# A change to a kernel

A Trainium2 kernel in raw Bass. Each change is traced through the code before it is run; then its result is given, and at the end why.

## The inputs

From the reference program:

~~~python
D_MODEL = 1024
BATCH = 1
SEQ = 512
DEPTH = 1
D_MIX = D_MODEL
ATTN_HEAD_DIM = 64
ATTN_HEADS = (D_MIX // 2) // ATTN_HEAD_DIM
ATTN_KV_HEADS = 2
ATTN_WIDTH = ATTN_HEADS * ATTN_HEAD_DIM
ATTN_KV_WIDTH = ATTN_KV_HEADS * ATTN_HEAD_DIM
WINDOW = 128
BLOCK = 128
ROPE_THETA = 10000.0
GLA_HEADS = 4
GLA_WIDTH = D_MIX - ATTN_WIDTH
GLA_DV = GLA_WIDTH // GLA_HEADS
GLA_DK = GLA_DV // 2
GLA_QK_WIDTH = GLA_HEADS * GLA_DK
GLA_GATE_RANK = 16
GLA_GATE_TAU = 16.0
GLA_CHUNK = 64
D_FF = 2816
PLE_DIM = 256
EPS = 1e-6
IN_SIZES = (ATTN_WIDTH, ATTN_KV_WIDTH, ATTN_KV_WIDTH,
            GLA_QK_WIDTH, GLA_QK_WIDTH, GLA_WIDTH, GLA_GATE_RANK, GLA_WIDTH)
D_IN = sum(IN_SIZES)
DEPTH_2 = 2
MEM_LEN = 256
BLOCK_Q = 128
CONV_W = 3
CONV_CH = D_MODEL // 2
DIFF_HEADS = 4
DIFF_HEAD_DIM = 64
DIFF_V_DIM = 2 * DIFF_HEAD_DIM
DIFF_QK = DIFF_HEADS * 2 * DIFF_HEAD_DIM
DIFF_WIDTH = DIFF_HEADS * DIFF_V_DIM
EVEN_IN = 3 * CONV_CH + 2 * DIFF_QK + DIFF_WIDTH
SB_HEADS = 16
def setup_inputs(seed=0):
    out = dict(first_inputs(seed))
    for name, value in second_inputs(seed + 1).items():
        if name != "x":
            out[name + "_2"] = value
    return out
def setup_inputs(seed=0):
    import zlib
    import numpy as np
    out = dict(_drawn_inputs(seed))
    spreads = {}
    factors = {'q_norm': 8.0,
     'k_norm': 7.386,
     'attn_sinks': 8.0,
     'ple_gate_norm': 4.704,
     'norm_xattn_2': 8.0,
     'norm_mem_2': 8.0,
     'norm_ffn_2': 3.997,
     'even_q_gain_2': 7.149,
     'even_k_gain_2': 7.4,
     'even_subln_2': 6.174,
     'x_q_gain_2': 8.0,
     'x_k_gain_2': 8.0}
    for name, (base, spread) in spreads.items():
        noise = np.random.default_rng([zlib.crc32(name.encode()), seed]).standard_normal(out[name].shape)
        drawn = base * np.exp(spread * noise) if base else spread * noise
        out[name] = __import__('jax').numpy.asarray(drawn.astype(out[name].dtype))
    for name, factor in factors.items():
        out[name] = (out[name] * factor).astype(out[name].dtype)
    return out
~~~

## The kernel

This version passes the check below. Parts that the changes do not touch are left out, as marked.

~~~python
from contextlib import ExitStack
import concourse.bass as bass
import numpy as np
from concourse import mybir
P = 128
SEQ = 512
D = 1024
KT = D // P
DFF = 2816
FT = DFF // P
EPS = 1e-6
NEG = -1e30
TILES = 16
SLAB = TILES * P
NB = SEQ // P
# ... lines 16 to 50 left out
SLIDE_ITEMS = [(t, b) for t in range(4) for b in range(NB)]
DIFF_ITEMS = [(h, b) for h in range(4) for b in range(NB)]
CROSS_ITEMS = [(h, half) for h in range(4) for half in range(2)]
# ... lines 54 to 58 left out
CROSS_BESIDE = [("keys", 1), ("values", 1), ("keys", 2), ("keys", 3), ("half", 2), ("half", 2), ("half", 3), ("half", 3)]
# ... lines 60 to 64 left out
LEVELS = 7
# ... lines 66 to 75 left out
MASKED = 4
# ... lines 77 to 95 left out
    def done(self, sem):
        k = sem.name
        self.n[k] = self.n.get(k, 0) + 1
        self.eng.wait_ge(sem, self.i * self.per.get(k, 0) + self.n[k])
# ... lines 100 to 107 left out
def build(nc, wstream, gains, conv_w, lam_in, base, rope, later, gla_masks, alibi, gate_up,
          x_in, p_in, mem_in, out):
    ctx = ExitStack()
    with ctx:
        def sb(name, shape, dt=FP32, scope=ctx):
            return scope.enter_context(nc.sbuf_tensor(name, shape, dt))
# ... lines 114 to 134 left out
        sq = sb("sq", [P, 2, SEQ])
# ... lines 136 to 140 left out
            od_hi_even = sb("od_hi_even", [P, 2, FAR], FP32R, s)
        sums = sb("sums", [P, SEQ])
        tmp = sb("tmp", [P, SEQ])
        ident_r = sb("ident_r", [P, P], FP32R)
        neg_sinks = sb("neg_sinks", [P, 8])
        def gcol(name, k=0, n=1):
            return g_sb[:, GAIN[name] + k:GAIN[name] + k + n]
        with ExitStack() as s:
            h_hi = sb("h_hi", [P, 8, SEQ], FP32R, s)
            h_lo = sb("h_lo", [P, 8, SEQ], FP32R, s)
            sil = sb("sil", [P, 2, SEQ], FP32, s)
            with ExitStack() as t:
                conv_buf = sb("conv_buf", [P, 2, SEQ], FP32, t)
                u_buf = sb("u_buf", [P, 2, SEQ], FP32, t)
                cw = sb("cw", [P, FT, 2, 3], FP32, t)
                pl_p = sb("pl_p", [P, 2, SEQ], FP32, t)
            pl_e = sb("pl_e", [P, KT, SEQ], FP32, s)
            pl_hi = sb("pl_hi", [P, 2, SEQ], FP32R, s)
            pl_lo = sb("pl_lo", [P, 2, SEQ], FP32R, s)
        with ExitStack() as s:
            m1_gq = sb("m1_gq", [P, 2, SEQ], FP32, s)
            m1_gk = sb("m1_gk", [P, 2, SEQ], FP32, s)
            m1_gv = sb("m1_gv", [P, NB, SEQ], FP32, s)
            m1_gog = sb("m1_gog", [P, 4, SEQ], FP32, s)
            m1_b = sb("m1_b", [P, 2, SEQ], FP32, s)
            m1_q = sb("m1_q", [P, 4, SEQ], FP32, s)
            m1_la = sb("m1_la", [P, 2, SEQ], FP32, s)
            gl_end = sb("gl_end", [P, 2, NB], FP32, s)
# ... lines 169 to 185 stand in the diff
            ev_y = sb("ev_y", [P, 4, SEQ], FP32, s)
            ev_q = sb("ev_q", [P, 4, SEQ], FP32, s)
            ev_k = sb("ev_k", [P, 4, SEQ], FP32, s)
            ev_v = sb("ev_v", [P, NB, SEQ], FP32, s)
            ev_c = sb("ev_c", [P, 2, SEQ], FP32, s)
            ev_s = sb("ev_s", [P, 3, 2, SEQ], FP32, s)
            ev_pt = sb("ev_pt", [P, 2, SEQ], FP32, s)
            ev_bias = sb("ev_bias", [P, 4, SEQ], FP32R, s)
            ev_lam = sb("ev_lam", [P, 4, 64], FP32, s)
        with ExitStack() as s:
            cr_q = sb("cr_q", [P, KT, SEQ], FP32, s)
            with ExitStack() as t:
                cr_m = sb("cr_m", [P, KT, MEM], FP32, t)
            cr_s = sb("cr_s", [P, 2, 2, MEM], FP32, s)
            cr_pt = sb("cr_pt", [P, 2, 4 * P], FP32, s)
            cr_k = sb("cr_k", [P, KT, MEM], FP32, s)
            cr_mhi = sb("cr_mhi", [P, KT, MEM], FP32R, s)
            cr_mlo = sb("cr_mlo", [P, KT, MEM], FP32R, s)
            cr_v = sb("cr_v", [P, 2, D], FP32, s)
        with ExitStack() as s:
            od_q = sb("od_q", [P, KT, SEQ], FP32, s)
            od_k = sb("od_k", [P, KT, SEQ], FP32, s)
            od_v = sb("od_v", [P, NB, D], FP32, s)
            od_mask = sb("od_mask", [P, 3, P], FP32, s)
            od_later = sb("od_later", [P, 3, P], FP32R, s)
            od_a = sb("od_a", [P, 2, TRI], FP32, s)
        ps = ctx.enter_context(nc.psum_tensor("ps", [P, 8, SEQ], FP32))
        w_landed = [sem(f"w_landed{i}") for i in range(2)]
# ... lines 214 to 243 left out
        v_step = sem("v_step")
# ... lines 245 to 262 left out
        gl_x_ready = sem("gl_x_ready")
        gl_kend_ready = sem("gl_kend_ready")
        gl_c_ready = sem("gl_c_ready")
        gl_qk_ready = sem("gl_qk_ready")
        gl_p_ready = sem("gl_p_ready")
        gl_a_ready = sem("gl_a_ready")
        gl_kt_ready = sem("gl_kt_ready")
        gl_kn_ready = sem("gl_kn_ready")
# ... lines 271 to 292 left out
        a_made = sem("a_made")
        stick_ready = sem("stick_ready")
        o_read = sem("o_read")
        aux = {k: sem("landed_" + k) for k in
               ["m1_c", "gup", "gl_mask", "p", "bias", "lam", "mem0", "mem1", "taps0", "taps1", "od_mask"]}
        out_written = sem("out_written")
        SS = 4
        JOB_BANKS = [4, 7]
        def pair_of(c):
            if AT_MIX1 + MIX1_FIRST <= c < AT_MIX1 + MIX1_FIRST + 2:
                return 0
            if AT_MIX1 + MIX1_SLABS <= c < AT_MIX1 + MIX1_SLABS + DOWN:
                return [5, 0, 2, 5][c - AT_MIX1 - MIX1_SLABS]
            if AT_EVEN + EVEN_FIRST <= c < AT_EVEN + EVEN_SLABS:
                return 2
            if c == AT_EVEN + EVEN_SLABS:
                return 6
            return 2 * (c % 2)
        def acc(c, j):
            return ps[:, pair_of(c) + j, :]
        def acc_rows(c):
            b = pair_of(c)
            return ps[:, b:b + 2, :].rearrange("p b (r n) -> p (b r) n", r=2)
        def scores_of(it, j, w):
            return ps[:, 4 + 2 * (it % 2) + j, 0:w]
        def piece_of_slab(tile, q):
            n = KT // PIECES * P
            return tile.rearrange("p (j q n) -> p j q n", j=2, q=PIECES, n=n)[:, :, q, :]
# ... lines 321 to 326 stand in the diff
            return m1_c[:, 0:2 * SEQ].rearrange("p (t n) -> p t n", t=2)
        def keys_bank(at):
            return 2 * (at % 2)
        rs_emb = rs[:, 0, :]
        def emb_bank(o):
            b = pair_of(AT_EMB)
            return ps[:, [b, b + 1, 5, 6, 7][o % 5], :]
        def query_bank(job):
            return 6 + job % 2
        def unit_bank(u):
            return [4, 6, pair_of(AT_ODD + ODD_SLABS - 2)][u]
        def unit_z(u):
            return ps[:, unit_bank(u):unit_bank(u) + 2, 0:UNIT_COLUMNS[u]]
        def stick_bank(t):
            return pair_of(AT_ODD + ODD_SLABS - 1) + t % 2
        def unit_parts(t, u):
            at, w = UNIT_AT[u], UNIT_COLUMNS[u]
            if u == 0 and t % 2 == 0:
                tiles = (od_s_even, od_hi_even, od_lo_even)
            else:
                tiles = (od_s, od_hi, od_lo)
            return [tile[:, :, at:at + w] for tile in tiles]
        def head_sums():
            return ps[:, 4:6, 256:512]
        def spread(ap, n):
            return ap.unsqueeze(1).to_broadcast([ap.shape[0], n, ap.shape[1]])
        block = ctx.enter_context(nc.Block())
        @block.sync
# ... lines 355 to 388 left out
        def _(pe):
            n = {"op": 0, "h": 0, "sq": 0, "job": 0, "rot": 0, "it": 0, "xsq": 0, "norm": 0, "pair": 0}
# ... lines 391 to 395 left out
            def to_features(c, off=0, hi=op_hi, lo=op_lo, kt=KT, cols=SEQ, wait=None, last=False,
# ... lines 397 to 399 left out
                for k in range(kt):
# ... lines 401 to 407 left out
                    for j in range(2):
                        o, w = acc(c, j)[:, 0:cols], slice((j * kt + k) * P, (j * kt + k + 1) * P)
# ... lines 410 to 427 left out
            def sum_squares(tiles, mat=ones, cols=SEQ, bank=None):
# ... lines 429 to 431 left out
                for k in range(tiles):
                    pe.wait_ge(sq_ready, n["sq"] + 1)
                    mm_(ps[:, bank, 0:cols], mat, sq[:, n["sq"] % 2, 0:cols],
                        start=(k == 0), stop=(k == tiles - 1)).then_inc(sq_summed, 1)
                    n["sq"] += 1
# ... lines 437 to 451 left out
            def sum_pair():
# ... lines 453 to 455 left out
                mm_(ps[:, query_bank(n["job"]), :], ones, sq[:, n["sq"] % 2, :], start=True, stop=True
                    ).then_inc(sq_summed, 2)
                n["sq"] += 2
                n["job"] += 1
            def by_halves(c, kt, half, hi=h_hi, lo=h_lo, last=False):
                start_slab(c)
                for j in range(2):
                    for k in range(kt):
                        o, w = acc(c, j), slice((j * kt + k) * P, (j * kt + k + 1) * P)
# ... lines 465 to 469 left out
                    mm.then_inc(slab_done if j else half, 1)
            def embeddings(c):
                start_slab(c)
                pe.wait_ge(p_cut, 2)
                for o in range(KT):
                    if o >= 5:
                        pe.wait_ge(emb_kept, o - 4)
                    for k in range(2):
                        w = slice((o * 2 + k) * P, (o * 2 + k + 1) * P)
# ... lines 479 to 482 left out
            def mlp(at, emb=False):
                def up(c, off=0, wait=None, pieces=False):
                    to_features(c, off, wait=wait, pieces=pieces)
                def down(c, size, off, h, emb=False):
                    for d in range(DOWN):
                        if c + d == SLABS - 1:
                            by_halves(c + d, size, half_done)
                        else:
                            to_features(c + d, off, h_hi, h_lo, size, wait=(h_ready, h) if d == 0 else None)
# ... lines 492 to 515 left out
            def quarter_features(c, q, halves_first=False):
# ... lines 517 to 519 left out
                for k in range(KT // 2 * upper, KT // 2 * (upper + 1)):
                    w = slice((j * KT + k) * P, (j * KT + k + 1) * P)
# ... lines 522 to 528 left out
            def eighth_features(c, e):
# ... lines 530 to 532 left out
                for k in range(2 * (e % 4), 2 * (e % 4) + 2):
                    w = slice((j * KT + k) * P, (j * KT + k + 1) * P)
# ... lines 535 to 553 left out
            def attention(slabs, items, score_parts, p_blocks, outputs, turn_banks, between, scored=None):
                i0, N, T = n["it"], len(items), len(turn_banks)
                pe.wait_ge(rs_used, n["job"])
                for i in range(N + 3):
                    if i < N:
# ... lines 559 to 562 left out
                        parts = score_parts(i, *items[i])
                        for o, l, r, _ in parts:
                            mm_(o, l, r, start=True, stop=False, skip_group_check=True)
                        for o, _, _, bias in parts:
# ... lines 567 to 618 left out
            def slide_scores(i, t, b):
                lo = max(b - 1, 0) * P
                w = (b + 1) * P - lo
                return [(ps[:, 4 + 2 * (i % 2) + j, 0:w], m1_q[64 * j:64 * j + 64, t, b * P:(b + 1) * P],
                         m1_k[64 * j:64 * j + 64, lo:(b + 1) * P], m1_band[:, 2 * P - w:2 * P]) for j in range(2)]
            def slide_between(i):
                if i < len(SLIDE_ITEMS):
                    eighth_positions(AT_MIX1 + MIX1_FIRST + i // 8, i % 8)
                else:
                    eighth_features(AT_MIX1 + MIX1_FIRST + i // 8, i % 8)
            def slide_blocks(it, t, b):
                return [m1_s[:, it % 3, j, a * P:(a + 1) * P] for j in range(2) for a in range(2 if b else 1)]
            def slide_out(it, t, b):
                w = 2 if b else 1
                if b == 0 and t >= 1:
                    pe.wait_ge(slide_copied, t)
                for a in range(w):
                    for j in range(2):
                        mm = mm_(ps[64 * j:64 * j + 64, 3, b * P:(b + 1) * P],
                                 m1_v[:, b - w + 1 + a, 64 * j:64 * j + 64],
                                 m1_pt[:, it % 2, (j * w + a) * P:(j * w + a + 1) * P],
                                 start=(a == 0), stop=(a == w - 1))
                mm.then_inc(pv_ready, 1)
            pe.wait_ge(rot_read, n["rot"])
            pe.wait_ge(z_ready, 2)
            pe.wait_ge(ident_ready, 1)
            pe.wait_ge(band_ready, 1)
            attention(AT_MIX1 + MIX1_FIRST, SLIDE_ITEMS, slide_scores, slide_blocks, slide_out, [2],
                      slide_between)
# ... lines 648 to 654 stand in the diff
                    if 0 < l <= MASKED:
                        pe.wait_ge(gl_a_ready, 2 * (l - 1) + bp + 1)
                    elif l > MASKED:
                        pe.wait_ge(gl_c_ready, 2 * (l - 1 - MASKED) + bp + 1)
                    elif bp:
                        pe.wait_ge(gl_s_ready, NB - 1)
                    for b in range(2):
                        for t in range(2):
                            for j in range(2):
                                o = (2 * b + t) * P
                                at = slice((2 * bp + b) * P, (2 * bp + b + 1) * P)
                                mm = mm_(ps[:, 4 + 2 * bp + j, o:o + P], k[64 * j:64 * j + 64, t, at],
                                         q[64 * j:64 * j + 64, t, at], start=True, stop=True)
                    mm.then_inc(gl_p_ready, 1)
                for e in beside:
                    gl_fill(e)
            def gl_fill(e):
                eighth_features(AT_MIX1 + MIX1_FIRST + e // 8, e % 8)
            pe.wait_ge(gl_kend_ready, 1)
            for t in range(2):
                for b in range(NB - 1):
                    mm = nc.tensor.transpose(ps[:, 4 + t, b * P:(b + 1) * P], k_to_end()[:, t, b * P:(b + 1) * P], ident)
            mm.then_inc(gl_kt_ready, 1)
            gl_fill(19)
            pe.wait_ge(gl_kn_ready, 2)
            for b in range(NB - 1):
                for t in range(2):
# ... lines 682 to 688 stand in the diff
            gl_products(0, [21])
            for l in range(1, LEVELS + 1):
                gl_products(l, GL_FILL.get(l, []))
            pe.wait_ge(acc_free, AT_MIX1 + MIX1_SLABS + 2)
            for b in range(1, NB):
                for t in range(2):
                    for j in range(2):
                        h = 2 * t + j
                        mm_(ps[:, h, b * P:(b + 1) * P], gl_state[64 * j:64 * j + 64, b - 1, t, :],
                            rs[64 * j:64 * j + 64, t, b * P:(b + 1) * P], start=(b == 1), stop=False,
                            skip_group_check=True)
            for bp in range(2):
                pe.wait_ge(gl_c_ready, 2 * (LEVELS - MASKED) + bp + 1)
                for j in range(2):
                    for b in range(2):
                        for t in range(2):
                            h, blk = 2 * t + j, 2 * bp + b
                            mm = mm_(ps[:, h, blk * P:(blk + 1) * P], m1_gv[:, blk, h * P:(h + 1) * P],
                                     gl_a[:, bp, 4 * j + 2 * b + t, :], start=False, stop=(blk == NB - 1),
                                     skip_group_check=True)
            mm.then_inc(gl_o_ready, 1)
            def half_features(c, upper):
                for k in range(KT // 2 * upper, KT // 2 * (upper + 1)):
                    if not upper and c == AT_MIX1 + MIX1_SLABS:
                        if k:
                            sum_squares(1)
                        pe.wait_ge(op_ready, n["op"] + k + 1)
                    if upper:
                        pe.wait_ge(op_ready, n["op"] + k + 1)
                    for j in range(2):
                        o, w = acc(c, j), slice((j * KT + k) * P, (j * KT + k + 1) * P)
# ... lines 720 to 770 left out
            def out_tile(c, k, first=False, last=False):
                pe.wait_ge(op_ready, n["op"] + DIFF_OPERANDS.index(k) + 1)
                for j in range(2):
                    o, w = acc(c, j), slice((j * KT + k) * P, (j * KT + k + 1) * P)
# ... lines 775 to 779 left out
            def head_sum(h):
                pe.wait_ge(sq_ready, n["sq"] + 1)
                for j in range(2):
                    mm = mm_(head_sums()[:, j, :], ones, sq[:, n["sq"] % 2, j * 256:(j + 1) * 256],
                             start=True, stop=True, skip_group_check=True)
                mm.then_inc(sq_summed, 1)
                n["sq"] += 1
# ... lines 787 to 825 left out
            def cross(at, layer):
# ... lines 827 to 829 left out
                def project_keys(h):
# ... lines 831 to 836 left out
                    for k in range(KT):
                        if h == 0:
                            pe.wait_ge(mem_ready, KT * layer + k + 1)
                        for j in range(2):
                            o, w = ps[:, keys, j * MEM:(j + 1) * MEM], slice((j * KT + k) * P, (j * KT + k + 1) * P)
# ... lines 842 to 867 left out
                def out_part(j, tiles):
                    c = at + CROSS_SLABS
                    for k in tiles:
                        pe.wait_ge(op_ready, n["op"] + k + 1)
                        w = slice((j * KT + k) * P, (j * KT + k + 1) * P)
# ... lines 873 to 889 left out
                for i in range(N + 2):
                    if i < N:
                        h, half = CROSS_ITEMS[i]
                        if half == 0:
# ... lines 894 to 896 left out
                        for j in range(2):
                            at_q = slice((2 * half + j) * P, (2 * half + j + 1) * P)
# ... lines 899 to 926 left out
                    if i >= 2:
                        h, half = CROSS_ITEMS[i - 2]
# ... lines 929 to 932 left out
                        elif half == 0 and h >= 1:
# ... lines 934 to 936 left out
                        for d in range(2):
                            for a in range(2):
                                mm = mm_(ps[:, out_bank(h, d), half * 256:half * 256 + 256],
# ... lines 940 to 973 left out
            def stick_exponent(t, u):
                pe.wait_ge(softplus_cut, 3 * t + u + 1)
                for j in range(2):
                    for kb in UNITS[u]:
                        z = block_at(kb)[1]
                        for b in range(kb, NB):
# ... lines 980 to 986 left out
            def stick_out(t):
                if t >= 2:
                    pe.wait_ge(o_read, t - 1)
                for kb in reversed(range(NB)):
# ... lines 991 to 993 left out
                    for j in range(2):
                        mm = mm_(ps[64 * j:64 * j + 64, stick_bank(t), kb * P:SEQ],
                                 od_v[:, kb, (2 * t + j) * 64:(2 * t + j + 1) * 64], od_a[:, j, at:at + w],
                                 start=(kb == NB - 1), stop=(kb == 0), skip_group_check=True)
# ... lines 998 to 1022 left out
        def _(act):
            done = Signals(act).done
            n = {"sq": 0, "job": 0, "tile": 0, "it": 0, "h": 0, "conv": 0, "summed": 0, "xsq": 0, "norm": 0,
                 "used": 0}
            f_ = nc.scalar.activation
            def high(c, off=0, half=0):
                if c >= SLABS:
                    return
                act.wait_ge(w_landed[c % 2], 16 * half + 16 * (c // 2))
# ... lines 1032 to 1035 left out
                f_(w_hi[:, c % 4, :], w_raw[:, c % 2, :], ACT.Copy).then_inc(w_hi_ready, 1)
# ... lines 1037 to 1040 left out
            def square(src):
                if n["sq"] >= 2:
                    act.wait_ge(sq_summed, n["sq"] - 1)
                f_(sq[:, n["sq"] % 2, 0:src.shape[1]], src, ACT.Square).then_inc(sq_ready, 1)
                n["sq"] += 1
# ... lines 1046 to 1052 left out
            def inverse_rms(size, cols=SEQ, tiles=1, bank=None, src=None):
# ... lines 1054 to 1063 left out
                f_(o, src, ACT.Ln, bias=gcol("eps"), scale=1.0 / size).then_inc(a_step, 1)
                done(a_step)
                f_(o, o, ACT.Exp, scale=-0.5).then_inc(rs_ready, 1)
                n["job"] += 1
            def square_sum(src, to=sq):
                if n["xsq"] >= 2:
                    act.wait_ge(xsq_used, n["xsq"] - 1)
                f_(to[:, n["xsq"] % 2, 0:src.shape[1]], src, ACT.Square).then_inc(xsq_ready, 1)
                n["xsq"] += 1
            def norm_x(name, at, early):
                def high_part(k):
                    f_(op_hi[:, k, :], x[:, k, :], ACT.Copy, scale=gcol(name, k)).then_inc(op_hi_ready, 1)
# ... lines 1076 to 1104 left out
            def inverse_rms_x(row=rs_x, columns=rs_col[:, 0:NB]):
# ... lines 1106 to 1110 left out
                for dst, src in pairs:
                    f_(dst, src, ACT.Ln, bias=gcol("eps"), scale=1.0 / D).then_inc(a_step, 1)
                    done(a_step)
                for dst, _ in pairs:
                    ins = f_(dst, dst, ACT.Exp, scale=-0.5)
                ins.then_inc(rs_x_ready, 1)
            def mlp(at, conv=False, emb=False):
# ... lines 1118 to 1120 left out
                def finish_up(c, f, i):
                    if conv:
                        act.wait_ge(scaled_ready, 8 * i + (n["h"] + f + 1))
                        act.wait_ge(h_ready, 8 * i + (n["h"] + f))
                        for j in range(2):
# ... lines 1126 to 1128 left out
                            f_(conv_buf[:, j, :], u_buf[:, j, :], ACT.Copy, scale=tap).then_inc(tap_ready, 1)
                        act.wait_ge(conv_ready, 8 * i + (n["conv"] + f + 1))
                        f_(sil[:, c % 2, :], conv_buf[:, 0, :], ACT.Silu).then_inc(sil_ready, 1)
                    else:
                        act.wait_ge(scaled_ready, 8 * i + (n["h"] + f + 1))
                        f_(sil[:, c % 2, :], sil[:, c % 2, :], ACT.Silu).then_inc(sil_ready, 1)
# ... lines 1135 to 1148 left out
                if emb:
                    high(AT_EMB + 3)
                    for o in range(KT):
# ... lines 1152 to 1156 left out
                        if o < KT - 1:
                            f_(pl_e[:, o, :], emb_bank(o), ACT.Copy).then_inc(emb_kept, 1)
# ... lines 1159 to 1168 left out
            def memory_high(layer):
                act.wait_ge(aux[f"mem{layer}"], 16)
                for k in range(KT):
                    if layer == 0:
                        square_sum(cr_m[:, k, :], cr_k)
                    f_(cr_mhi[:, k, :], cr_m[:, k, :], ACT.Copy, scale=gcol(f"mem{layer}", k)
                       ).then_inc(mem_hi_ready, 1)
            def exponentials(it, s, width, sinks=None, ring=3):
                act.wait_ge(m_ready, it + 1)
                st = 10 * (it % 3)
                for j in range(2):
                    o = s[:, it % ring, j, 0:width]
                    ins = f_(o, scores_of(it, j, width), ACT.Exp, bias=stat[:, st + 2 + j:st + 3 + j], scale=0.125,
                             accum_out=stat[:, st + 4 + j:st + 5 + j])
                    if sinks is not None:
                        ins = f_(stat[:, st + 6 + j:st + 7 + j], gcol("sinks", sinks + j), ACT.Exp,
                                 bias=stat[:, st + 2 + j:st + 3 + j])
                ins.then_inc(e_ready, 1)
            def copy_turned(it, pt, width, banks):
# ... lines 1188 to 1190 left out
                f_(pt[:, it % 2, 0:width], ps[:, banks[it % len(banks)], 0:width], ACT.Copy
# ... lines 1192 to 1206 left out
            def high_piece(c, q):
                act.wait_ge(piece_landed[c][q], 16)
                f_(piece_of_slab(w_hi[:, c, :], q), piece_of_slab(w_raw[:, c, :], q), ACT.Copy
                   ).then_inc(piece_hi_ready if q < PIECES - 1 else w_hi_ready, 1)
            logs_and_exps()
            for q in range(PIECES):
# ... lines 1213 to 1216 left out
                for k in range(2 * q, 2 * q + 2):
                    f_(op_hi[:, k, :], x[:, k, :], ACT.Copy, scale=gcol("ffn1", k)).then_inc(op_hi_ready, 1)
# ... lines 1219 to 1224 left out
            f_(ident_r[:], ident, ACT.Copy).then_inc(ident_ready, 1)
# ... lines 1226 to 1234 left out
            f_(m1_band[:], m1_c[:, 2 * SEQ + P:M1C], ACT.Copy).then_inc(band_ready, 1)
# ... lines 1236 to 1244 left out
            high(c + 6)
            square_made(m1_k[:], c + 2)
            inverse_rms(64)
            high(c + 7)
            high(c + 8)
            act.wait_ge(z_ready, 2)
            sp = sq[:].rearrange("p a n -> p (a n)")
            f_(sp, m1_la[:].rearrange("p a n -> p (a n)"), ACT.Abs).then_inc(a_step, 1)
            done(a_step)
            f_(sp, sp, ACT.Exp, scale=-1.0).then_inc(a_step, 1)
            done(a_step)
            f_(sp, sp, ACT.Ln, bias=1.0).then_inc(soft_ready, 1)
            def slide_exps(it, i):
                t, b = SLIDE_ITEMS[i]
                exponentials(it, m1_s, 2 * P if b else P, sinks=2 * t)
            def to_start():
                f_(m1_la[:], m1_b[:], ACT.Exp)
                f_(gl_end[:], m1_b[:].rearrange("p t (b n) -> p t b n", n=P)[:, :, :, P - 1], ACT.Exp
                   ).then_inc(gl_x_ready, 1)
            def to_end(t):
                if t == 0:
                    act.wait_ge(gl_e_ready, 1)
                for b in range(NB):
                    at = slice(b * P, (b + 1) * P)
                    ins = f_(m1_la[:, t, at], m1_b[:, t, at], ACT.Exp, scale=-1.0,
                             bias=m1_b[:, t, (b + 1) * P - 1:(b + 1) * P])
                if t:
# ... lines 1272 to 1278 stand in the diff
                      c, {}, {16: lambda: high(c + 11)},
                      {4: to_start, 6: lambda: to_end(0), 7: lambda: to_end(1), 9: lambda: high(c + 9),
# ... lines 1281 to 1287 stand in the diff
                    act.wait_ge(gl_p_ready, 2 * l + bp + 1)
                    if l == MASKED:
                        act.wait_ge(gl_a_ready, 2 * (MASKED - 1) + bp + 1)
                    for j in range(0, P, 2 * half):
                        rows = slice(j // 32 * 32, j + half)
                        ins = f_(gl_a[rows, bp, :, j + half:j + 2 * half],
                                 gl_raw(bp)[rows, :, j + half:j + 2 * half], ACT.Copy)
                    ins.then_inc(gl_c_ready, 1)
            for l in range(2, LEVELS + 1):
                level_exp(l)
                if l > MASKED:
                    gl_cornered(l - 1)
            gl_cornered(LEVELS)
            act.wait_ge(acc_free, AT_MIX1 + MIX1_SLABS + 2)
            f_(m1_gog[:], m1_gog[:], ACT.Silu).then_inc(silu_ready, 1)
            logs_and_exps()
            act.wait_ge(gl_o_ready, 1)
            square(ps[:, 0, :])
            for h in range(4):
                if h < 3:
                    square(ps[:, h + 1, :])
                inverse_rms(P)
            for d in range(-1, DOWN - 1):
                high(AT_MIX1 + MIX1_SLABS + d + 3)
            norm_x("ffn2", AT_MLP2, False)
            load("p", pl_p[:].rearrange("p a n -> p (a n)"), p_in)
            mlp(AT_MLP2, emb=True)
            norm_x("ple_gate", AT_PLE, True)
# ... lines 1316 to 1318 left out
            def gate(k):
# ... lines 1320 to 1323 left out
                f_(pl_g[:, k % 2, :], pl_g[:, k % 2, :], ACT.Sigmoid).then_inc(gated, 1)
# ... lines 1325 to 1329 left out
            def mixer_high(k):
                f_(op_hi[:, k, :], x[:, k, :], ACT.Copy, scale=gcol("mix0", k)).then_inc(op_hi_ready, 1)
# ... lines 1332 to 1357 left out
            for h in range(4):
                ins = f_(ev_bias[:, h, :], ev_s[:, h // 2, h % 2, :], ACT.Copy)
# ... lines 1360 to 1368 left out
            f_(stat[:, 32:34], stat[:, 32:34], ACT.Exp).then_inc(lam_exps, 1)
# ... lines 1370 to 1390 left out
            inverse_rms_x(rs_mem, rs_col[:, NB:NB + 2])
            def cross(at, layer):
# ... lines 1393 to 1412 left out
                for i in range(N + 1):
                    if i < N:
# ... lines 1415 to 1417 left out
                        for j in range(2):
                            ins = f_(cr_s[:, it % 2, j, :], ps[:, 4 + i % 2, j * MEM:(j + 1) * MEM], ACT.Exp,
# ... lines 1420 to 1442 left out
            for d in range(12):
# ... lines 1444 to 1446 left out
                elif d == 6:
                    act.wait_ge(aux["od_mask"], 16)
                    f_(od_later[:], od_mask[:], ACT.Copy).then_inc(later_ready, 1)
            def soft(t, u):
                buf, _, _ = unit_parts(t, u)
                act.wait_ge(z_done, 3 * t + u + 1)
                f_(buf, unit_z(u), ACT.Exp).then_inc(a_step, 1)
                done(a_step)
                f_(buf, buf, ACT.Ln, bias=1.0).then_inc(sp_ready, 1)
            def weights(t, u):
                act.wait_ge(arg_ready, 3 * t + u + 1)
                f_(od_a[:, :, UNIT_AT[u]:UNIT_AT[u] + UNIT_COLUMNS[u]], unit_z(u), ACT.Exp).then_inc(a_made, 1)
# ... lines 1459 to 1480 left out
        def _(dve):
# ... lines 1482 to 1511 left out
            def add_squares(k, cols=SEQ, made=sq):
# ... lines 1513 to 1547 left out
            def onto_x(c, d, off=0, half=1.0):
                dve.wait_ge(slab_done, off + (c + 1))
                for j in range(2):
                    ins = v.scalar_tensor_tensor(x[:, 2 * d + j, :], acc(c, j), half, x[:, 2 * d + j, :],
# ... lines 1552 to 1572 left out
            def keep_rows(c, dst, cols=256):
                dve.wait_ge(slab_done, c + 1)
                v.tensor_tensor(dst, acc_rows(c)[:, :, 0:cols], rs_rows(NB, cols), ALU.mult).then_inc(acc_free, 1)
                done(acc_free)
            def low(c, off=0):
                if c >= SLABS:
                    return
                dve.wait_ge(w_hi_ready, off + (c + 1))
                v.tensor_tensor(w_lo[:, c % 4, :], w_raw[:, c % 2, :], w_hi[:, c % 4, :].bitcast(FP32),
                                ALU.subtract).then_inc(w_ready, 1)
            def update_and_norm(c, name, scale=1.0, early=False, first=0, beside=None):
                for d in range(DOWN - 1):
                    onto_x(c + d, d, 0, scale)
                    if d >= first:
                        low(c + d + 3)
# ... lines 1588 to 1602 left out
            def mlp(at, name, conv=False, scale=0.5, emb=False):
# ... lines 1604 to 1637 left out
                low(at + 2)
                low(at + 3)
# ... lines 1640 to 1643 left out
                with dve.Fori(0, 2) as i:
                    mine.enter(i, per)
                    for f in range(1, 8):
                        up(at + f, f, i)
                        low(at + f + 3, 12 * i)
                    for d in range(DOWN):
                        onto_x(at + 8 + d, d, 12 * i, scale)
                        low(at + 8 + d + 3, 12 * i)
                    up(at + 12, 8, i)
                    low(at + 12 + 3, 12 * i)
                mine.leave(2)
                for f in range(1, GROUPS[2]):
                    up(at + 24 + f, 16 + f, 0)
                    low(at + 24 + f + 3)
                n["h"] += FT
                n["taps"] += 2 * FT if conv else 0
                if emb:
# ... lines 1661 to 1664 left out
                    low(AT_EMB + 3)
# ... lines 1666 to 1710 left out
            def attention(N, maxs, probs, outs, c, between, ends, beside={}, outs_first=False):
                i0 = n["it"]
                for i in range(N + 4):
                    if i >= 4 and outs_first:
# ... lines 1715 to 1719 left out
                    if i >= 4 and not outs_first:
                        outs(i0 + i - 4, i - 4)
                    if i - 1 in ends:
                        low(c + ends[i - 1] + 3)
# ... lines 1724 to 1751 left out
            low(c + 2)
# ... lines 1753 to 1765 left out
            low(c + 3)
            keep(c + 1, [m1_q[:, 2, :], m1_q[:, 3, :]])
            low(c + 4)
# ... lines 1769 to 1771 left out
            low(c + 5)
# ... lines 1773 to 1778 left out
            v.tensor_tensor(m1_v[:], acc_rows(c + 3)[:, :, 0:P], rs_rows(NB, P), ALU.mult).then_inc(v_step, 1)
            done(v_step)
            v.tensor_tensor(m1_gv[:, :, 0:P], acc_rows(c + 3)[:, :, P:2 * P], rs_rows(NB, P),
                            ALU.mult).then_inc(acc_free, 1)
            done(acc_free)
            for t in range(2, 4):
                rotated(m1_q[:, t, :])
            low(c + 6)
            head_norm([m1_k[:]], [gcol("k")])
            keep(c + 4, [m1_gq[:, 0, :], m1_gq[:, 1, :]], scale=64 ** -0.5)
            rotated(m1_k[:])
            low(c + 7)
            dve.wait_ge(gate_ready, 1)
            for t in range(2):
                v.tensor_scalar(m1_la[:, t, :], ps[:, 6 + t, :], gcol("gate_b", t), None,
                                ALU.add).then_inc(z_ready, 1)
                done(z_ready)
            v.tensor_scalar(neg_sinks[:], gcol("sinks", 0, 8), -1.0, None, ALU.mult).then_inc(v_step, 1)
            done(v_step)
            def keep_values(k):
                if k == 0:
                    keep_rows(c + 6, m1_gv[:, :, P:3 * P])
                else:
                    keep_rows(c + 7, m1_gv[:, :, 3 * P:4 * P], cols=P)
            def slide_out(it, i):
                t, b = SLIDE_ITEMS[i]
                if b == NB - 1:
                    dve.wait_ge(pv_ready, it + 1)
                    v.tensor_copy(m1_q[:, t, :], ps[:, 3, :]).then_inc(slide_copied, 1)
# ... lines 1808 to 1813 stand in the diff
                v.scalar_tensor_tensor(e_flat, e_flat, 0.0, sq[:].rearrange("p a n -> p (a n)"),
                                       ALU.min, ALU.subtract).then_inc(v_step, 1)
                done(v_step)
                v.tensor_scalar(e_flat, e_flat, 1.0 / 16.0, None, ALU.mult).then_inc(v_step, 1)
                done(v_step)
            def running_sums(t):
                for b in range(NB):
                    at = slice(b * P, (b + 1) * P)
                    v.tensor_tensor_scan(m1_b[:, t, at], ones, m1_la[:, t, at], 0.0, ALU.mult, ALU.add
                                         ).then_inc(v_step, 1)
                    done(v_step)
            def from_start():
                dve.wait_ge(gl_x_ready, 1)
                v.tensor_tensor(rs[:], m1_gq[:], m1_la[:], ALU.mult).then_inc(gl_e_ready, 1)
                done(gl_e_ready)
# ... lines 1829 to 1835 stand in the diff
                v.tensor_tensor(ee[:, :, half:size], bb[:, :, half:size], mid, ALU.subtract).then_inc(gl_e_ready, 1)
                done(gl_e_ready)
            def from_end():
                dve.wait_ge(gl_x_ready, 2)
                v.tensor_tensor(k_to_end(), m1_gk[:], m1_la[:], ALU.mult).then_inc(gl_kend_ready, 1)
                done(gl_kend_ready)
# ... lines 1842 to 1867 stand in the diff
                    if l == 0:
                        ins = v.tensor_tensor(gl_a[:, bp, :, :], gl_raw(bp), spread(ident, 8), ALU.mult)
                    else:
                        ins = v.copy_predicated(gl_a[:, bp, :, :], spread(level_mask(l), 8), gl_raw(bp))
                    ins.then_inc(gl_a_ready, 1)
                    done(gl_a_ready)
            def gl_states():
                dve.wait_ge(gl_u_ready, 1)
                v.tensor_copy(gl_state[:, 0, :, :], ps[:, 6:8, 0:P]).then_inc(gl_s_ready, 1)
                done(gl_s_ready)
                for b in range(2, NB):
                    for t in range(2):
                        ins = v.scalar_tensor_tensor(gl_state[:, b - 1, t, :], gl_state[:, b - 2, t, :],
                                                     gl_end[:, t, b - 1:b], ps[:, 6 + t, (b - 1) * P:b * P],
                                                     ALU.mult, ALU.add)
                        if t:
                            ins.then_inc(gl_s_ready, 1)
                            done(gl_s_ready)
# ... lines 1886 to 1903 stand in the diff
                operand(t, m1_q[:, t, :])
            dve.wait_ge(silu_ready, 1)
            dve.wait_ge(gl_o_ready, 1)
            for h in range(4):
                apply(tmp[:], ps[:, h, :], gcol("gla_out"))
                v.tensor_tensor(tmp[:], tmp[:], m1_gog[:, h, :], ALU.mult).then_inc(v_step, 1)
                done(v_step)
                operand(4 + h, tmp[:])
            low(c + 12)
            update_and_norm(AT_MIX1 + MIX1_SLABS, "ffn2")
            dve.wait_ge(aux["p"], 16)
            for k in range(2):
                cut(pl_p[:, k, :], pl_hi[:, k, :], pl_lo[:, k, :], p_cut)
            def scale_embedding(tiles):
                for k in tiles:
                    v.scalar_tensor_tensor(pl_e[:, k, :], pl_e[:, k, :], gcol("ple", k), rs_emb, ALU.mult,
                                           ALU.mult).then_inc(v_step, 1)
                    done(v_step)
            def beside_down(d):
                if d == 1:
                    use_rs_x()
                    dve.wait_ge(emb_kept, KT - 1)
                    scale_embedding(range(4, KT))
            mlp(AT_MLP2, "ple_gate", emb=True)
            low(AT_PLE + 2)
            use_rs_x()
            low(AT_PLE + 3)
            def gate(k):
# ... lines 1932 to 1945 left out
            for d in range(DOWN - 1):
# ... lines 1947 to 1952 left out
                if d < DOWN - 2:
                    low(AT_PLE + 4 + d)
# ... lines 1955 to 1967 left out
            low(AT_EVEN + 2)
# ... lines 1969 to 2004 left out
            for d in range(5):
# ... lines 2006 to 2012 left out
                low(c + d + 3)
            keep_rows(c + 5, ev_v[:, :, 256:512])
            low(c + 8)
# ... lines 2016 to 2037 left out
            def diff_out(it, i):
                h, b = DIFF_ITEMS[i]
                if b == NB - 1:
# ... lines 2041 to 2060 left out
            attention(len(DIFF_ITEMS),
# ... lines 2062 to 2066 left out
                      outs_first=True)
            low(AT_EVEN + EVEN_SLABS + 2)
# ... lines 2069 to 2072 left out
            def cross(at, layer):
# ... lines 2074 to 2079 left out
                def keep_values(h):
                    c = at + VALUE_SLABS[h]
                    dve.wait_ge(slab_done, c + 1)
                    v.tensor_tensor(cr_v[:, :, h * 256:(h + 1) * 256],
                                    ps[:, 2 - keys_bank(at), :].rearrange("p (a n) -> p a n", a=2),
                                    rs_rows(2, 256, NB), ALU.mult).then_inc(acc_free, 1)
# ... lines 2086 to 2089 left out
                def add_pair(h):
                    at_sq = SQUARES_BEFORE_CROSS[layer] + 2 * h + 2
                    a, b = sq[:, at_sq % 2, :], sq[:, 1 - at_sq % 2, :]
# ... lines 2093 to 2097 left out
                low(at + 2)
# ... lines 2099 to 2102 left out
                low(at + 3)
                use_rs_x()
                low(at + 4)
                low(at + 5)
                for h in range(4):
# ... lines 2108 to 2113 left out
                    low(at + QUERY_SLABS[h] + 4)
                i0, N = n["it"], len(CROSS_ITEMS)
                for i in range(N + 3):
# ... lines 2117 to 2151 left out
                    if i - 1 in CROSS_ENDS:
                        low(at + CROSS_ENDS[i - 1] + 4)
# ... lines 2154 to 2158 left out
            low(AT_ODD + 2)
            use_rs_x()
            for d in range(4):
                keep(AT_ODD + d, [od_q[:, 2 * d, :], od_q[:, 2 * d + 1, :]], scale=0.125)
                low(AT_ODD + d + 3)
            for d in range(4):
                keep(AT_ODD + 4 + d, [od_k[:, 2 * d, :], od_k[:, 2 * d + 1, :]])
                low(AT_ODD + d + 7)
# ... lines 2167 to 2179 left out
            for d in range(4):
                if d == 3:
                    low(AT_ODD + 14)
                    softplus(0, 0)
                keep_rows(AT_ODD + 8 + d, od_v[:, :, d * 256:(d + 1) * 256])
                if d < 3:
                    low(AT_ODD + d + 11)
# ... lines 2187 to 2211 left out
def _pair(a, b):
    s = np.zeros((P, SLAB), a.dtype)
    flat = np.concatenate([a.reshape(P, -1), b.reshape(P, -1)], axis=1)
    s[:, :flat.shape[1]] = flat
# ... lines 2216 to 2227 left out
def _mlp(up_a, up_b, down):
# ... lines 2229 to 2231 left out
    for size in GROUPS:
        out += [_pair(a[f + i], b[f + i]) for i in range(size)]
        rows = down[f * P:(f + size) * P]
        out += _features(rows)
        f += size
# ... lines 2237 to 2239 left out
def _shape_constants():
# ... lines 2241 to 2254 left out
    for l in range(1, MASKED):
        size, half = 1 << l, 1 << (l - 1)
        gla.append((i // size == j // size) & (i % size < half) & (j % size >= half))
    gla = np.concatenate(gla, axis=1).astype(np.uint8).view(f)
    dist = np.arange(P)[:, None] + (NB - 1) * P - np.arange(SEQ)[None, :]
# ... lines 2260 to 2346 left out
~~~

## The check

Each version is built for the chip and then run in the instruction-level simulator with its race detector on. The run must end, and the outputs must be finite and agree with the reference within bounds. A version can fail by a data race, a semaphore race, a deadlock, NaN or inf, wrong values, a read of memory that it has not written, or a refusal by the build. The simulator fills memory that was never written with NaN and refuses most reads of bytes that still belong to an earlier tile.

## Change 1, to the kernel above

~~~diff
--- before.py
+++ after.py
@@ -169,17 +169,18 @@
             with ExitStack() as t:
                 m1_gup = sb("m1_gup", [16, 2, P], FP32, t)
                 m1_k = sb("m1_k", [P, SEQ], FP32, t)
+                m1_band = sb("m1_band", [P, 2 * P], FP32R, t)
                 m1_v = sb("m1_v", [P, NB, P], FP32, t)
-                m1_band = sb("m1_band", [P, 2 * P], FP32R, t)
                 m1_s = sb("m1_s", [P, 3, 2, 2 * P], FP32, t)
                 m1_pt = sb("m1_pt", [P, 2, 4 * P], FP32, t)
                 m1_c = sb("m1_c", [P, M1C], FP32, t)
             with ExitStack() as t:
-                gl_mask = sb("gl_mask", [P, (MASKED - 1) * P // 4], FP32, t)
-                gl_state = sb("gl_state", [P, NB - 1, 2, P], FP32, t)
                 gl_q = sb("gl_q", [P, 2, SEQ], FP32, t)
                 gl_k = sb("gl_k", [P, 2, SEQ], FP32, t)
+                gl_state = sb("gl_state", [P, NB - 1, 2, P], FP32, t)
                 gl_a = sb("gl_a", [P, 2, 8, P], FP32, t)
+                gl_pad = sb("gl_pad", [P, 2 * P], FP32, t)
+                gl_mask = sb("gl_mask", [P, (MASKED - 1) * P // 4], FP32, t)
         with ExitStack() as s:
             pl_g = sb("pl_g", [P, 2, SEQ], FP32, s)
         with ExitStack() as s:
@@ -321,6 +322,10 @@
         def level_mask(l):
             m = gl_mask[:].bitcast(mybir.dt.uint8)
             return m[:, (l - 1) * P:l * P]
+        def gl_decay(l):
+            return m1_la if l % 2 else sq
+        def gl_turned(t, n):
+            return gl_k[:, t, n]
         def gl_raw(bp):
             return ps[:, 4 + 2 * bp:6 + 2 * bp, :].rearrange("p c (a n) -> p (c a) n", n=P)
         def k_to_end():
@@ -648,7 +653,7 @@
             pe.wait_ge(slide_copied, 4)
             pe.wait_ge(e_ready, n["it"])
             def gl_products(l, beside):
-                q, k = (m1_gq, m1_gk) if l == 0 else (gl_q, gl_k)
+                q, k = [(m1_gq, m1_gk), (gl_q, m1_la)][l] if l <= 1 else (gl_q, gl_k)
                 if l > 0:
                     pe.wait_ge(gl_qk_ready, l)
                 for bp in range(2):
@@ -682,7 +687,8 @@
                     for j in range(2):
                         h = 2 * t + j
                         mm = mm_(ps[64 * j:64 * j + 64, 6 + t, b * P:(b + 1) * P],
-                                 sq[:, t, b * P + 64 * j:b * P + 64 * j + 64], m1_gv[:, b, h * P:(h + 1) * P],
+                                 gl_turned(t, slice(b * P + 64 * j, b * P + 64 * j + 64)),
+                                 m1_gv[:, b, h * P:(h + 1) * P],
                                  start=True, stop=True)
             mm.then_inc(gl_u_ready, 1)
             gl_fill(20)
@@ -1272,7 +1278,7 @@
                     ins.then_inc(gl_x_ready, 1)
             def level_exp(l):
                 act.wait_ge(gl_e_ready, l + 1)
-                f_(m1_la[:], m1_la[:], ACT.Exp).then_inc(gl_x_ready, 1)
+                f_(gl_decay(l)[:], gl_decay(l)[:], ACT.Exp).then_inc(gl_x_ready, 1)
             load("gl_mask", gl_mask[:], gla_masks)
             attention(len(SLIDE_ITEMS), slide_exps,
                       lambda it, i: copy_turned(it, m1_pt, 4 * P if SLIDE_ITEMS[i][1] else 2 * P, [2]),
@@ -1281,7 +1287,8 @@
                               11: lambda: high(c + 10), 13: lambda: level_exp(1)})
             act.wait_ge(gl_kt_ready, 1)
             for t in range(2):
-                f_(sq[:, t, 0:(NB - 1) * P], ps[:, 4 + t, 0:(NB - 1) * P], ACT.Copy).then_inc(gl_kn_ready, 1)
+                f_(gl_turned(t, slice(0, (NB - 1) * P)), ps[:, 4 + t, 0:(NB - 1) * P], ACT.Copy
+                   ).then_inc(gl_kn_ready, 1)
             def gl_cornered(l):
                 half = 1 << (l - 1)
                 for bp in range(2):
@@ -1808,6 +1815,8 @@
                     done(slide_copied)
             b_flat = m1_b[:].rearrange("p a n -> p (a n)")
             e_flat = m1_la[:].rearrange("p a n -> p (a n)")
+            def flat(tile):
+                return tile[:].rearrange("p a n -> p (a n)")
             def log_decays():
                 dve.wait_ge(z_ready, 2)
                 dve.wait_ge(soft_ready, 1)
@@ -1829,7 +1838,7 @@
             def gl_decays(l):
                 half, size = 1 << (l - 1), 1 << l
                 bb = b_flat.rearrange("p (a n) -> p a n", n=size)
-                ee = e_flat.rearrange("p (a n) -> p a n", n=size)
+                ee = flat(gl_decay(l)).rearrange("p (a n) -> p a n", n=size)
                 mid = bb[:, :, half - 1:half].to_broadcast([P, 2 * SEQ // size, half])
                 v.tensor_tensor(ee[:, :, 0:half], mid, bb[:, :, 0:half], ALU.subtract).then_inc(v_step, 1)
                 done(v_step)
@@ -1842,26 +1851,26 @@
             log_decays()
             running_sums(0)
             keep(c + 5, [m1_gk[:, 0, :], m1_gk[:, 1, :]])
+            def gl_scaled(l):
+                half, size = 1 << (l - 1), 1 << l
+                parts = lambda t: flat(t).rearrange("p (a n) -> p a n", n=size)
+                a, b, to = (0, size, m1_la) if l == 1 else (half, half, gl_k)
+                dve.wait_ge(gl_x_ready, l + 2)
+                if l > 1:
+                    dve.wait_ge(gl_p_ready, 2 * l)
+                v.tensor_tensor(parts(gl_q)[:, :, a:size], parts(m1_gq)[:, :, a:size],
+                                parts(gl_decay(l))[:, :, a:size], ALU.mult).then_inc(v_step, 1)
+                done(v_step)
+                v.tensor_tensor(parts(to)[:, :, 0:b], parts(m1_gk)[:, :, 0:b], parts(gl_decay(l))[:, :, 0:b],
+                                ALU.mult).then_inc(gl_qk_ready, 1)
+                done(gl_qk_ready)
             attention(len(SLIDE_ITEMS),
                       lambda it, i: maxima(it, 2 * P if SLIDE_ITEMS[i][1] else P, 2 * SLIDE_ITEMS[i][0]),
                       lambda it, i: probabilities(it, m1_s, 2 * P if SLIDE_ITEMS[i][1] else P, sinks=True),
                       slide_out, c, None, {},
                       {0: lambda: running_sums(1), 4: from_start, 5: lambda: low(c + 8), 7: lambda: keep_values(0),
                        9: from_end, 10: lambda: gl_decays(1), 12: lambda: low(c + 9), 15: lambda: keep_values(1),
-                       16: lambda: low(c + 10), 17: lambda: low(c + 11)}, outs_first=True)
-            def gl_scaled(l):
-                half, size = 1 << (l - 1), 1 << l
-                parts = lambda t: t[:].rearrange("p a n -> p (a n)").rearrange("p (a n) -> p a n", n=size)
-                a, b = (0, size) if l == 1 else (half, half)
-                dve.wait_ge(gl_x_ready, l + 2)
-                if l > 1:
-                    dve.wait_ge(gl_p_ready, 2 * l)
-                v.tensor_tensor(parts(gl_q)[:, :, a:size], parts(m1_gq)[:, :, a:size], parts(m1_la)[:, :, a:size],
-                                ALU.mult).then_inc(v_step, 1)
-                done(v_step)
-                v.tensor_tensor(parts(gl_k)[:, :, 0:b], parts(m1_gk)[:, :, 0:b], parts(m1_la)[:, :, 0:b],
-                                ALU.mult).then_inc(gl_qk_ready, 1)
-                done(gl_qk_ready)
+                       16: lambda: low(c + 10), 17: lambda: low(c + 11), 18: lambda: gl_scaled(1)}, outs_first=True)
             def gl_masked(l):
                 for bp in range(2):
                     dve.wait_ge(gl_p_ready, 2 * l + bp + 1)
@@ -1886,18 +1895,17 @@
                         else:
                             ins.then_inc(v_step, 1)
                             done(v_step)
-            gl_scaled(1)
             gl_decays(2)
             gl_states()
             dve.wait_ge(aux["gl_mask"], 16)
             gl_masked(0)
             for l in range(2, LEVELS + 1):
-                if l > 2:
-                    gl_decays(l)
                 if l - 1 < MASKED:
                     gl_masked(l - 1)
                 gl_scaled(l)
-                if l == 3:
+                if l < LEVELS:
+                    gl_decays(l + 1)
+                if l == 5:
                     keep(c + 8, [m1_gog[:, 0, :], m1_gog[:, 1, :]])
             keep(c + 9, [m1_gog[:, 2, :], m1_gog[:, 3, :]])
             for t in range(4):
~~~

### Trace

1. The hunks, in order.
- Allocation: `m1_band` moves ahead of `m1_v` in the first `t` scope. The second `t` scope becomes `gl_q`, `gl_k`, `gl_state`, `gl_a`, a new `gl_pad`, `gl_mask`.
- New helpers: `gl_decay(l)` is `m1_la` for odd l and `sq` for even l. `gl_turned(t, n)` is `gl_k[:, t, n]`.
- PE `gl_products`: level 1 takes `(gl_q, m1_la)`; levels 2 to 7 take `(gl_q, gl_k)`.
- PE state matmuls: the stationary operand comes from `gl_k` in place of `sq`.
- ACT `level_exp(l)`: in place on `gl_decay(l)`.
- ACT copies of banks 4 and 5: written to `gl_k` in place of `sq`.
- DVE: helper `flat`; `gl_decays(l)` writes `gl_decay(l)`.
- DVE `gl_scaled`: level 1 writes its keys over `m1_la` and moves into the attention at item 18.
- DVE tail: `gl_decays(l + 1)` follows `gl_scaled(l)`; `keep(c + 8, ...)` moves from l = 3 to l = 5.

2. Byte layout of the two scopes, which reuse the same range, per partition from the scope's start, alignment padding left aside.
- First scope: `m1_gup` 0 to 1024, `m1_k` 1024 to 3072, `m1_band` 3072 to 4096, `m1_v` 4096 to 6144, `m1_s` (3·2·256·4 = 6144) 6144 to 12288, `m1_pt` (4096) 12288 to 16384, `m1_c` from 16384.
- Second scope: `gl_q` 0 to 4096, `gl_k` 4096 to 8192, `gl_state` (3·2·128·4 = 3072) 8192 to 11264, `gl_a` (8192) 11264 to 19456, `gl_pad` 19456 to 20480, `gl_mask` (384) 20480 to 20864.
- The second scope grows by 1024 bytes; the first already reaches past 20480, since `m1_c[:, 2 * SEQ + P:M1C]` starts at 16384 + 4608 = 20992. No growth results.

3. Does the early DMA into `gl_mask` hit live bytes? `load("gl_mask", ...)` is issued by ACT before the attention. It now covers `m1_c` columns 1024 to 1120. `k_to_end()` uses columns 0 to 1024, so `gl_pad` keeps the two apart, and the band source begins at column 1152. Columns 1024 to 1152 form one P-wide block; its readers are left out, as is the body of `load`. ACT has by then run `inverse_rms(64)` and `act.wait_ge(z_ready, 2)`, which DVE raises after `rotated(m1_k[:])`. The printed lines show no later use of those columns.

4. Does `gl_scaled(1)` at item 18 overwrite something in use? It writes `gl_q`, bytes 0 to 4096, over `m1_gup`, `m1_k` and `m1_band`. PE last reads `m1_k` and `m1_band` in `slide_scores` for item 15. DVE calls `maxima` for all 16 items; its body and its place in the loop are left out, but item 15's scores feed `m_ready`, and the loop of N + 4 = 20 trips handles `outs(i - 4)` first in each trip from 4 on (`outs_first=True`). At trip 18 `outs(14)` has b = 2 and waits for nothing. The order rests on the score wait in `maxima`, which trip 18 lies after if the pipeline offset is at most 2. `m1_v`, `m1_s` and `m1_pt`, still live until item 15's output, are not touched, because the keys go to `m1_la`.

5. Level 1 keys in place: `to` is `m1_la`, a = 0, b = 2, so output and second input are the same pattern. `gl_x_ready` counts `to_start` 1, `to_end(1)` 2, `level_exp(1)` 3, and `dve.wait_ge(gl_x_ready, l + 2)` asks 3. ACT issues `level_exp(1)` at its item 13, after `gl_e_ready` 2 from DVE item 10, as before. The `gl_q` product reads `m1_la` first and `done(v_step)` orders it before the overwrite. No cycle forms.

6. Next write of `m1_la` is `gl_decays(3)`, issued after `gl_scaled(2)`. PE reads `m1_la` in `gl_products(1)`, raising `gl_p_ready` to 3 and 4. `gl_scaled(2)` waits `gl_p_ready` ≥ 2·2 = 4 on the last matmul. The Trainium skill, "TensorE: Matmul & The Clock Gate", states that matmuls finish in program order, so 4 covers both halves. Closed by that wait.

7. ACT copies into `gl_k` (4096 to 8192), over `m1_v` and `m1_s[:, 0]`. ACT waits `gl_kt_ready` 1, raised on PE's last transpose, after `pe.wait_ge(slide_copied, 4)`. `slide_copied` 4 follows `pv_ready` for item 15 on DVE, so PE's reads of `m1_v` are complete. DVE's writes of `m1_s` slot 0 (item 15, 15 % 3 = 0) precede PE's turning of that item and so that output. ACT's own exponentials are covered by `pe.wait_ge(e_ready, n["it"])`. PE reads after `pe.wait_ge(gl_kn_ready, 2)`, columns up to 2·128 + 128 = 384, all written.

8. DVE's first write of `gl_k` is `gl_scaled(2)`. `gl_states()` has waited `gl_u_ready` 1, raised on the last state matmul, which came after `gl_kn_ready` 2. Both the ACT writes and the PE reads are done.

9. Does level 2 read unwritten `gl_k` bytes? `gl_scaled(2)` writes columns 0 and 1 of each group of 4. PE reads whole blocks `at`, for bp = 1 blocks 2 and 3, columns 256 to 512. The ACT copy wrote `gl_k[:, t, 0:384]` only. Before the change `gl_scaled(1)` filled all of `gl_k` with b = size. Now nothing under the name `gl_k` writes columns 386, 387, 390, 391, up to 510, 511 before `gl_products(2)`. For t = 0, columns 384 to 512 are bytes 4096 + 1536 = 5632 to 6144, which is `m1_v[:, 3, :]`. For t = 1 they are 7680 to 8192, which is `m1_s[:, 0, 1, 128:256]`. The matmul with bp = 1, b = 1, `k[64 * j:64 * j + 64, t, 384:512]`, reads those bytes while they still belong to `m1_v` and `m1_s`. The products of those rows are masked off later by `copy_predicated`, but the read itself is refused. This happens on every schedule.

10. `gl_q` is written whole at level 1 (a = 0, size 2), so its later partial writes leave no gap.

11. `gl_decays(2)` now writes `sq`, straight after the attention. The earlier contents were the softplus, read by DVE in `log_decays` under `done(v_step)`, after `soft_ready`. `level_exp(2)` waits `gl_e_ready` 3: `from_start` 1, `gl_decays(1)` 2, `gl_decays(2)` 3. `gl_decays(4)` rewrites `sq` after `gl_scaled(3)`, long after `gl_scaled(2)` read it with `done`. At l = 6, `gl_decays(7)` gives 8 and `level_exp(7)` waits 8. ACT's `square(ps[:, 0, :])` follows `gl_o_ready`, after all levels. The counts agree.

12. `keep(c + 8)` at l = 5: PE's fills depend on `GL_FILL` and `acc_free`, both left out. A stall here would come after level 2 in any case.

13. Weighing. The orderings of steps 4 to 8 and 11 close on printed waits or on left-out lines. Step 9 is certain: `gl_products(2)` with bp = 1 reads block 3 of `gl_k`, half of whose columns were never written as `gl_k`. The early mask DMA of step 3 is the only rival that would come sooner, and nothing printed shows a clash. The run is expected to stop on a read of bytes that still hold another tile's data.

Verdict before the run: it reads memory that it has not written, or goes out of bounds (chance of passing: 14 in 100).

### Result

The version read memory that it had not written, or went out of bounds.

~~~text
RuntimeError: Attempt to read data for sbuf tensor gl_k (id: 56) accessed memory that's potentially conflicting with
  - m1_v (line 113, 
~~~

## Trying a fix

Step 9 of the trace found this fault: the message's `gl_k` is read where the bytes still belong to `m1_v`, block 3 for t = 0, columns 384 to 512; the message is cut there. A repair must write block 3 before `gl_products(2)`. Turning that block too reuses ordered writes.

~~~diff
--- before.py
+++ after.py
@@ -678,5 +678,5 @@
             pe.wait_ge(gl_kend_ready, 1)
             for t in range(2):
-                for b in range(NB - 1):
+                for b in range(NB):
                     mm = nc.tensor.transpose(ps[:, 4 + t, b * P:(b + 1) * P], k_to_end()[:, t, b * P:(b + 1) * P], ident)
             mm.then_inc(gl_kt_ready, 1)
@@ -1288,6 +1288,5 @@
             act.wait_ge(gl_kt_ready, 1)
             for t in range(2):
-                f_(gl_turned(t, slice(0, (NB - 1) * P)), ps[:, 4 + t, 0:(NB - 1) * P], ACT.Copy
-                   ).then_inc(gl_kn_ready, 1)
+                f_(gl_turned(t, slice(0, SEQ)), ps[:, 4 + t, :], ACT.Copy).then_inc(gl_kn_ready, 1)
             def gl_cornered(l):
                 half = 1 << (l - 1)
~~~

`from_end` writes all of `k_to_end()`, so block 3 is finite and the two copies fill `gl_k` whole. The extra bytes lie in `m1_v` and slot 0 of `m1_s`, whose last uses the copy already follows; no semaphore count changes, and stale key rows stay masked. What remains is whatever the first fault hid, such as a stall from the later `keep(c + 8, ...)`, resting on left-out lines. Chance of passing: 72 in 100.

The patched version passed the check.

The run confirms that block 3 of `gl_k` now has a writer before `gl_products(2)`; it was not made on a chip. The patch ends the read of another tile's bytes, for both values of t. It gives up no part of the change and adds two transposes and wider copies. The two hunks were tested only together. By the code, the new values are filler. The masks drop their product rows at levels 2 and 3. At level 4 the try's word "masked" does not hold: with `rows = slice(j // 32 * 32, j + half)`, `gl_cornered` copies some of these rows into `gl_a`, and its level 5 copies write over them. By the code the outputs depend on those bytes neither before nor after the patch, so the patch only quiets the check.

## Why change 1 failed

In the passing kernel `gl_scaled(1)` filled all of `gl_k` with its keys, so every later whole-block read met written bytes. The simulator's rule decides the case: it refuses most reads, this matmul's among them, under one tensor's name of bytes that an earlier tensor still owns, even where the result is dropped. By the code, each key column feeds only its own output row and the stale rows are masked off or written over, so only the checker objects (not run on a chip).

The trace in hindsight. Step 9 decided it and holds: it compared the writers of `gl_k` with the range that PE reads. Step 3 rested on the left-out `load` and readers of `m1_c`; step 4 rested on the left-out `maxima` and a guessed pipeline offset; step 12 rested on the left-out `GL_FILL`. Step 13 called the mask load the only rival that would come sooner, but the early `gl_scaled(1)`, which step 4 left conditional, comes before `gl_products(2)` too. The patched version leaves all three places as the change made them and passes, so those doubts are settled for the simulator only.

To carry over. When a change redirects the one full write of a tile, list the remaining writers by column range and compare those that come before each later read with the full range of that read, including columns whose results are masked off later.
